# A change to a kernel

A Trainium2 kernel in Tile for eight cores. Each change is traced through the code before it is run; then its result is given, and at the end why.

## The inputs

From the reference program:

~~~python
D_MODEL = 2048
BATCH = 1
SEQ = 256
DEPTH = 1
N_MEM = 256
D_MIX = D_MODEL
D_CONV = 3 * D_MIX // 8
D_POOL = 3 * D_MIX // 8
D_XATT = D_MIX // 4
CONV_HEAD_DIM = 128
CONV_HEADS = D_CONV // CONV_HEAD_DIM
CONV_WIDTH = 3
POOL_WINDOWS = (2, 4, 8, 16)
POOL_GROUPS = len(POOL_WINDOWS)
POOL_GROUP_DIM = D_POOL // POOL_GROUPS
XATT_HEADS = 4
XATT_HEAD_DIM = D_XATT // XATT_HEADS
D_FF = ((8 * D_MODEL // 3 + 255) // 256) * 256
FFN_CONV_WIDTH = 3
D_IN = 3 * D_CONV + D_POOL + D_XATT
EPS = 1e-6
HEAD_DIM = 128
MIX_WIDTH = D_MODEL
A_HEADS = MIX_WIDTH // (2 * HEAD_DIM)
B_HEADS = MIX_WIDTH // (2 * HEAD_DIM)
A_WIDTH = A_HEADS * HEAD_DIM
B_WIDTH = B_HEADS * HEAD_DIM
DIFF_DIM = HEAD_DIM // 2
IN_WIDTH = 3 * A_WIDTH + 3 * B_WIDTH
DILATED_CONFIGS = ((128, 1), (512, 4), (2048, 16))
ROPE_THETA = 500000.0
ROPE_FRACTION = 4
D_FF_2 = ((-(-8 * D_MODEL // 3) + 255) // 256) * 256
Q_BLOCK = 128
RMS_EPS = 1e-6
SUBLN_EPS = 1e-5
NEG_INF = -1e30
def setup_float32(seed=0):
    out = dict(first_inputs(seed))
    for name, value in second_inputs(seed + 1).items():
        if name != "x":
            out[name + "_2"] = value
    return out
def setup_float32(seed=0):
    import zlib
    import numpy as np
    out = dict(_drawn_inputs(seed))
    spreads = {}
    factors = {'g_mem': 8.0,
     'ffn_conv_b': 5.265,
     'norm_attn_2': 2.68,
     'subln_2': 5.867,
     'norm_ffn_2': 4.275,
     'norm_final_2': 2.761}
    for name, (base, spread) in spreads.items():
        noise = np.random.default_rng([zlib.crc32(name.encode()), seed]).standard_normal(out[name].shape)
        drawn = base * np.exp(spread * noise) if base else spread * noise
        out[name] = __import__('jax').numpy.asarray(drawn.astype(out[name].dtype))
    for name, factor in factors.items():
        out[name] = (out[name] * factor).astype(out[name].dtype)
    return out
def setup_inputs():
    return {k: jnp.asarray(v).astype(jnp.bfloat16) for k, v in setup_float32(0).items()}
~~~

## The kernel

This version passes the check below. Parts that the changes do not touch are left out, as marked.

~~~python
import math
import numpy as np
import ml_dtypes
from concourse import mybir
import concourse.bass as bass
C = ("core_a", "core_b", "hbm")
BF = mybir.dt.bfloat16
H16 = mybir.dt.float16
F32 = mybir.dt.float32
ALU = mybir.AluOpType
ACTF = mybir.ActivationFunctionType
AX = mybir.AxisListType
D = 2048
T = 128
# ... lines 15 to 29 left out
def _tables():
# ... lines 31 to 34 left out
    rs = np.zeros((128, 2, 256), np.float32)
# ... lines 36 to 57 left out
    mult = (np.abs(q - k) <= 64).astype(np.float64) + ((q - k) % 4 == 0) + ((q - k) % 16 == 0)
# ... lines 59 to 70 left out
    pt = np.zeros((8, 128, 20), np.float32)
# ... lines 72 to 78 left out
def kernel(tc, ins, outs):
    nc = tc.nc
    pid = nc.partition_id()
    V, A, G, PE = nc.vector, nc.scalar, nc.gpsimd, nc.tensor
# ... lines 83 to 96 left out
    def wdma(out, in_, us=1.1):
        i = nc.sync.dma_start(out=out, in_=in_)
        ahead = 0.0
        for prev, c in reversed(hist):
            if ahead >= queued[0]:
                tc.add_manual_dep(i.ins, prev.ins.name,
                                  mybir.DependencyInfo(mybir.DependencyClass.Sync, mybir.DependencyReason.DATA),
                                  reason="pace")
                break
            ahead += c
        hist.append((i, us))
        return i
    def udma(out, in_):
        return nc.sync.dma_start(out=out, in_=in_)
    def sdma(out, in_):
        return nc.scalar.dma_start(out=out, in_=in_)
    def pbig():
        return big.tile([128, 512], F32, name="pb")
    def psm():
        return smp.tile([128, 512], F32, name="ps")
    def ptp(dt=H16):
        return pbig()[:].bitcast(dt)
# ... lines 119 to 123 left out
    pts = per.tile([128, 20], F32, name="pts")
    wdma(cb[:, 0:256], cb_d[:, 0:256])
    identb = cb[:, 0:128]
    identh = per.tile([128, 128], H16, name="identh")
    G.tensor_copy(out=identh[:], in_=identb)
# ... lines 129 to 132 left out
    G.tensor_copy(out=idf[:, 0, :], in_=identb)
    G.memset(idf[:, 1, :], 1.0)
    G.tensor_copy(out=idf[:, 2, :], in_=cb[:, 128:256])
# ... lines 136 to 141 left out
    mixall = [per.tile([128, 8, 320], H16, name=f"mixall{h}") for h in range(2)]
    xall = [per.tile([128, 8, 256], H16, name=f"xall{h}") for h in range(2)]
    x2all = [per.tile([128, 8, 256], H16, name=f"x2all{h}") for h in range(2)]
    rdall = [per.tile([128, 8, 256], H16, name=f"rdall{h}") for h in range(2)]
    stall = [[per.tile([128, 8, 2], F32, name=f"st{i}{h}") for h in range(2)] for i in range(3)]
# ... lines 147 to 149 left out
    def bcast(dst, src, **kw):
        s = sems.pop(0)
        inc = cc.remote_dma_broadcast_einops(dst, src, remote_sem=s, **kw)
        cc.wait_inc(s, inc, acquire=[dst])
    AGP = dict(repeat="R p f -> S p R f")
# ... lines 155 to 159 left out
    cw = per.tile([128, 4, 11], F32, name="cw")
    cwh = per.tile([128, 2, 11], H16, name="cwh")
# ... lines 162 to 168 left out
        G.tensor_tensor(out=out, in0=in_, in1=negh[:, 0:n], op=ALU.pow)
    negh = per.tile([128, 2], F32, name="negh")
    G.memset(negh[:], -0.5)
    def bcast_tok(vec):
        dg = wk.tile([128, 128], F32, name="dg")
        V.tensor_scalar(out=dg[:], in0=identf, scalar1=vec, scalar2=None, op0=ALU.mult)
        ps = psm()
        PE.matmul(ps[:, 0:128], onesf, dg[:], start=True, stop=True)
        rb = wk.tile([128, 128], F32, name="rb", bufs=4)
        A.copy(out=rb[:], in_=ps[:, 0:128])
        return rb
    def warm(n):
        ps = psm()
        for _ in range(n):
            PE.matmul(ps[:], identh[:], UB[:, 0:2, 0:256], start=True, stop=True)
    def table(func):
        tt = wk.tile([128, 1], F32, name="tt", bufs=2)
        A.activation(out=tt[:], in_=negh[:, 0:1], func=func)
    def evac(i, out, in_):
        if i % 2 == 0:
            V.tensor_copy(out=out, in_=in_)
        else:
            A.copy(out=out, in_=in_)
    esE = ExitStack()
    ea = esE.enter_context(tc.sbuf_pool(name="ea", bufs=1))
    rows = {}
    wg = [ffn.tile([128, 2, 1408], BF, name=f"wg{r}") for r in range(8)]
    for nm in ("x0", "x1"):
        rows[nm] = ea.tile([128, D], BF, name="r" + nm, tag="rows", bufs=2)
    rows["m0"] = ea.tile([128, D], BF, name="rm0", bufs=1)
    rows["m1"] = wg[4][:].rearrange("p t c -> p (t c)")[:, 0:D]
    wkv = ea.tile([128, 16, 128], BF, name="wkv")
    w1 = [ea.tile([128, 16, 96], BF, name=f"w1_{g}") for g in range(4)]
    w1q = ea.tile([128, 16, 128], BF, name="w1q")
    gsm = per.tile([128, 64], BF, name="gsm")
    gse = per.tile([128, 32], BF, name="gse")
    cwb = per.tile([128, 4], BF, name="cwb")
    wo1c = ea.tile([96, 8, 256], BF, name="wo1c")
    wo1p = ea.tile([96, 8, 256], BF, name="wo1p")
    wo1a = ea.tile([128, 4, 256], BF, name="wo1a")
    wop = ea.tile([96, 8, 256], H16, name="wop")
    pw = ea.tile([96, 4, 2, 192], BF, name="pw")
    pwT = ea.tile([96, 2, 4, 192], H16, name="pwT")
# ... lines 212 to 218 stand in the diff
    def w1half(w, c0, wid, q):
        src = ins["w_in"][0, :, bass.ds(c0, wid)].rearrange("(p j) c -> p j c", j=16)
        wdma(w[:, 8 * q:8 * q + 8, :], src[:, 8 * q:8 * q + 8, :], 1.46 if wid == 128 else 1.1)
    def gload(i, nm):
# ... lines 223 to 230 stand in the diff
    udma(gse[:, 0:16], ins["g_mem"][0].rearrange("(p j) -> p j", j=16))
    wdma(rows["m0"][:], ins["mem"][0, 0:128, :], 1.56)
    for q in range(2):
        w1half(w1q, (pid // 2) * 128 + 3072, 128, q)
    wdma(rows["m1"][:], ins["mem"][0, 128:256, :], 1.56)
    udma(pts[:], pt_d[bass.ds(pid, 1), :, :].rearrange("o p f -> (o p) f"))
    wdma(wkv[:], ins["w_kv"][0].rearrange("(p j) c -> p j c", j=16), 1.56)
    udma(cwb[0:96, 0:3], ins["conv_w"][0].rearrange("w c -> c w"))
    w1half(w1[3], pid * 96 + 3 * 768, 96, 0)
    udma(psc[:], ins["pool_scale"][0].rearrange("(g b p) -> p g b", g=4, b=2))
    w1half(w1[3], pid * 96 + 3 * 768, 96, 1)
    gload(0, "g_ffn")
    w1half(w1[1], pid * 96 + 768, 96, 0)
    gload(1, "norm_attn_2")
    w1half(w1[1], pid * 96 + 768, 96, 1)
    gload(2, "norm_ffn_2")
    w1half(w1[2], pid * 96 + 2 * 768, 96, 0)
    udma(gsm[:, 38:40], ins["g_final"].rearrange("(p t) -> p t", t=2))
    w1half(w1[2], pid * 96 + 2 * 768, 96, 1)
    udma(gsm[:, 40:41], ins["subln_2"][0].rearrange("(p o) -> p o", o=1))
    w1half(w1[0], pid * 96, 96, 0)
    w1half(w1[0], pid * 96, 96, 1)
    wdma(pw[:], ins["pool_w"][0].rearrange("g (p b) d -> p g b d", b=2), 0.9)
    cload(0)
    wdma(wo1p[:], wo[768:1536, :].rearrange("(r p) c -> p r c", p=96), 1.16)
    cload(1)
# ... lines 257 to 268 stand in the diff
                          reason="behind the exchange")
# ... lines 270 to 280 stand in the diff
    G.tensor_copy(out=gsx[:, 16:32], in_=gse[:, 16:32])
    cwf = per.tile([96, 3], F32, name="cwf")
    def rms_a(row):
        junk = wg[7][:].rearrange("p t c -> p (t c)")[:, 0:D]
        sq = wk.tile([128, 2], F32, name="sq", bufs=4)
        A.activation(out=junk, in_=row, func=ACTF.Square, accum_out=sq[:, 0:1])
        return sq
    def rms_b(sq):
        G.tensor_scalar(out=sq[:, 0:1], in0=sq[:, 0:1], scalar1=1.0 / D, scalar2=1e-6, op0=ALU.mult, op1=ALU.add)
        inv_sqrt(sq[:, 1:2], sq[:, 0:1])
        return sq[:, 1:2]
    def transpose_rows(row, dstT, h, gcol, both=False):
        rv = row.rearrange("k (p j) -> k j p", j=16)
        for b in range(2):
            pt = ptp(BF)
            for j in range(8):
                PE.transpose(pt[:, j * 128:(j + 1) * 128], rv[:, b * 8 + j, :], identb)
            if b == 1 and both:
                for j in range(8):
                    c = gcol + 8 + j
                    A.activation(out=dstT[b][:, j, h * T:(h + 1) * T], in_=pt[:, j * 128:(j + 1) * 128], func=ACTF.Copy, scale=gsx[:, c:c + 1])
                continue
            V.tensor_tensor(out=dstT[b][:, :, h * T:(h + 1) * T],
                            in0=pt.rearrange("p (j t) -> p j t", j=8),
                            in1=gsx[:, gcol + b * 8:gcol + b * 8 + 8].unsqueeze(2).to_broadcast([128, 8, 128]),
                            op=ALU.mult)
    def bcast_tok2(vecs):
        ps = psm()
        for h in range(2):
            dg = wk.tile([128, 128], F32, name="dg")
            V.tensor_scalar(out=dg[:], in0=identf, scalar1=vecs[h], scalar2=None, op0=ALU.mult)
            PE.matmul(ps[:, h * T:(h + 1) * T], onesf, dg[:], start=True, stop=True)
        rb = ea.tile([128, 256], F32, name="rbe", bufs=2)
        A.copy(out=rb[:], in_=ps[:, 0:256])
        return rb
    memT = [wg[5 + b][:].rearrange("p t c -> p (t c)")[:, 0:D].bitcast(H16).rearrange("p (j t) -> p j t", j=8) for b in range(2)]
    xT_ = ea.tile([128, 16, 256], H16, name="xT")
    xT = [xT_[:, 0:8, :], xT_[:, 8:16, :]]
    kvp = ea.tile([128, 256], H16, name="kvp")
# ... lines 320 to 328 stand in the diff
    S2 = ea.tile([96, 272], F32, name="S2")
    S4 = ea.tile([96, 272], F32, name="S4")
    S8 = ea.tile([96, 272], F32, name="S8")
    for t_ in (Ub[:, 0:2], Vb[:, 0:16], S2[:, 0:16], S4[:, 0:16], S8[:, 0:16]):
        G.memset(t_, 0.0)
    pm = [ea.tile([128, 320], H16, name=f"pm{h}") for h in range(2)]
    for h in range(2):
        G.memset(pm[h][96:128, 0:256], 0.0)
    rx, rm = [], []
    for h in range(2):
        q = rms_a(rows[f"x{h}"][:])
        transpose_rows(rows[f"x{h}"][:], xT, h, 16)
        rx.append(rms_b(q))
    sqm = []
    for h in range(2):
        row = rows["m1"] if h else rows["m0"][:]
        sqm.append(rms_a(row))
    psq = pbig()
    transpose_rows(rows["m0"][:], memT, 0, 0)
    zmm("q", psq, 0)
# ... lines 349 to 354 stand in the diff
    kps = pbig()
    for j in range(16):
        PE.matmul(kps[:, 0:256], wkv[:, j, :], memT[j // 8][:, j % 8, :], start=(j == 0), stop=(j == 15))
    rbm = bcast_tok2(rm)
    V.tensor_tensor(out=kvp[:], in0=kps[:, 0:256], in1=rbm[:], op=ALU.mult)
# ... lines 360 to 366 stand in the diff
    rbq = ea.tile([96, 256], F32, name="rbq")
    G.tensor_tensor(out=rbq[:], in0=rb[0:96, :], in1=rb[0:96, :], op=ALU.mult)
    psu = pbig()
    zmm(1, psu, 0)
    qT = ea.tile([128, 256], H16, name="qT")
# ... lines 372 to 378 stand in the diff
    for h in range(2):
        PE.matmul(scs[:, h * 256:(h + 1) * 256], qT[:, h * T:(h + 1) * T], KT[:], start=True, stop=True)
    pt = ptp()
# ... lines 382 to 458 stand in the diff
            for b in range(2):
                PE.matmul(ps[0:96, c * 256:(c + 1) * 256], pwT[:, b, g, c * 96:(c + 1) * 96], wo1p[:, g * 2 + b, :],
                          start=(b == 0), stop=(b == 1))
        evac(g, wop[:, g * 2:g * 2 + 2, :], ps[0:96, :].rearrange("p (c n) -> p c n", c=2))
    V.tensor_copy(out=gsf[:, 32:38], in_=gsm[:, 32:38])
    g_ffn, g_at, g_f2, g_fin1 = gsf[:, 32:34], gsf[:, 34:36], gsf[:, 36:38], gsf[:, 38:40]
    ggat = per.tile([128, 2], F32, name="ggat")
    gsub = per.tile([128, 1], F32, name="gsub")
    ls = per.tile([128, 4], F32, name="ls")
    neglam = ls[:, 3:4]
    def late_small():
        V.tensor_copy(out=gsf[:, 38:41], in_=gsm[:, 38:41])
        G.tensor_tensor(out=ggat[:], in0=g_fin1, in1=g_at, op=ALU.mult)
        G.tensor_scalar(out=gsub[:], in0=gsf[:, 40:41], scalar1=0.8, scalar2=None, op0=ALU.mult)
# ... lines 473 to 475 left out
        G.tensor_tensor(out=lp, in0=lqv[:, :, 0, :], in1=lqv[:, :, 1, :], op=ALU.mult)
        V.tensor_reduce(out=ls[:, 0:2], in_=lp, axis=AX.X, op=ALU.add)
        A.activation(out=ls[:, 0:2], in_=ls[:, 0:2], func=ACTF.Exp)
        V.tensor_tensor(out=ls[:, 2:3], in0=ls[:, 1:2], in1=ls[:, 0:1], op=ALU.subtract)
        V.tensor_scalar(out=ls[:, 3:4], in0=ls[:, 2:3], scalar1=-(0.8 - 0.6 * math.exp(0.0)), scalar2=None, op0=ALU.add)
    last_xp = [None]
    def send_x(h, ps, rg, g_list, dst, fin1=False):
# ... lines 483 to 487 left out
        V.tensor_tensor(out=xs, in0=ps[:, 0:256].rearrange("p (t n) -> p t n", t=2), in1=xs, op=ALU.add)
# ... lines 489 to 494 left out
        for i, src in enumerate(srcs):
            s2 = wk.tile([128, 2, T], BF, name=f"s2_{i}", bufs=2 - i)
            A.activation(out=s2[:], in_=src, func=ACTF.Square)
            sqs.append(s2)
        return sqs
    rgt = per.tile([128, 2, 2, T], F32, name="rgt")
    def res_g(h, g_list):
        G.tensor_tensor(out=rgt[:, h, :, :], in0=resid[:, :, h * T:(h + 1) * T], in1=g_list.unsqueeze(2).to_broadcast([128, 2, T]), op=ALU.mult)
    def send_stats(sqs, sts):
        ps = psm()
        st = wk.tile([128, 2], F32, name="stp", bufs=2)
        for i, s2 in enumerate(sqs):
            for t in range(2):
                PE.matmul(ps[:, i:i + 1], s2[:, t, :], onesb[:], start=(t == 0), stop=(t == 1))
        if len(sqs) == 1:
            V.tensor_copy(out=st[:], in_=ps[:, 0:1].to_broadcast([128, 2]))
        else:
            V.tensor_copy(out=st[:], in_=ps[:, 0:2])
        bcast(sts[:], st[:], **AGP)
    def recv_rstd(sts):
        sm = wk.tile([128, 4], F32, name="rs", bufs=4)
        V.tensor_reduce(out=sm[:, 0:2], in_=sts[:].rearrange("p r s -> p s r"), axis=AX.X, op=ALU.add)
        V.tensor_scalar(out=sm[:, 0:1], in0=sm[:, 0:1], scalar1=1.0 / D, scalar2=1e-6, op0=ALU.mult, op1=ALU.add)
        inv_sqrt(sm[:, 2:3], sm[:, 0:1])
        return sm
    def out1(h):
# ... lines 521 to 542 stand in the diff
    table(ACTF.Silu)
    esE.close()
    la = es.enter_context(tc.sbuf_pool(name="la", bufs=1, reuse_waits="tile"))
    wd = [la.tile([128, 6, 512], BF, name=f"wd{n}") for n in range(4)]
    for n in range(4):
        G.memset(wd[n][64:128, 5, :], 0.0)
    load_down("w_down")
    w2 = [la.tile([128, 8, 2, 128], BF, name=f"w2_{g}") for g in range(4)]
    w2v = la.tile([128, 8, 2, 256], BF, name="w2v")
    wo2 = la.tile([128, 8, 2, 256], BF, name="wo2")
    wi2 = ins["w_in_2"][0]
    for g, c0 in enumerate((0, 1024, 3072, 4096)):
        for t in range(2):
            src = wi2[:, bass.ds(pid * 128 + c0, 128)].rearrange("(r p t) c -> t p r c", r=8, t=2)[t]
            for q in range(2):
                wdma(w2[g][:, 4 * q:4 * q + 4, t, :], src[:, 4 * q:4 * q + 4, :], 0.73)
    for g, c0 in enumerate((2048, 5120)):
        for t in range(2):
            src = wi2[:, bass.ds(pid * 128 + c0, 128)].rearrange("(r p t) c -> t p r c", r=8, t=2)[t]
            for q in range(2):
                wdma(w2v[:, 4 * q:4 * q + 4, t, g * 128:(g + 1) * 128], src[:, 4 * q:4 * q + 4, :], 0.73)
    queued[0] = 1.6
    wdma(cb[:, 256:1024], cb_d[:, 256:1024], 0.6)
    wdma(cb[:, 1024:NCB], cb_d[:, 1024:NCB], 0.6)
    for i in range(2):
        wdma(cf[:, 512 * i:512 * i + 512], cf_d[:, 512 * i:512 * i + 512], 0.8)
    for y in range(2):
        src = ins["w_out_2"][0][y * 1024:(y + 1) * 1024, :].rearrange("(r p) c -> p r c", p=128)
# ... lines 571 to 617 stand in the diff
        nb = j1 - j0
        pv = ps[:, 0:nb * 128].rearrange("p (s t) -> p s t", s=nb)
        rbb = rb[:].unsqueeze(1).to_broadcast([128, nb, T])
        c = wk.tile([128, 4, T], H16, name="cc", bufs=4)
        if conv:
            V.tensor_tensor(out=UB[:, j0:j1, 2 + o:2 + o + T], in0=pv, in1=rbb, op=ALU.mult)
        else:
            V.tensor_tensor(out=c[:, 0:nb, :], in0=pv, in1=rbb, op=ALU.mult)
        yield
        taps = []
        if conv:
            for w, E in ((1, G), (0, G if bi == 1 else V)):
                tp = wk.tile([128, 4, T], H16, name=f"tap{w}", bufs=2)
                E.tensor_tensor(out=tp[:, 0:nb, :], in0=UB[:, j0:j1, w + o:w + o + T],
                                in1=cwh[:, w, j0:j1].unsqueeze(2).to_broadcast([128, nb, T]), op=ALU.mult)
                taps.append(tp)
            for s in range(nb):
                i = j0 + s
                A.activation(out=c[:, s, :], in_=UB[:, i, 2 + o:2 + o + T], func=ACTF.Identity, scale=cw[:, 2, i:i + 1], bias=cw[:, 3, i:i + 1])
        yield
        if conv:
            for w in (1, 0):
                V.tensor_tensor(out=c[:, 0:nb, :], in0=c[:, 0:nb, :], in1=taps[w][:, 0:nb, :], op=ALU.add)
        yield
        sg = wk.tile([64, 4, T], H16, name="sg", bufs=2)
        A.activation(out=sg[:, 0:nb, :], in_=c[0:64, 0:nb, :], func=ACTF.Silu)
        yield
        for odd in range(2):
            n = (nb + 1 - odd) // 2
            V.tensor_tensor(out=act[h][64 * odd:64 * odd + 64, j0 // 2:j0 // 2 + n, :], in0=sg[:, odd:nb:2, :],
                            in1=c[64:128, odd:nb:2, :], op=ALU.mult)
    def down1_mm(ps, h, n, ks):
        for k in ks:
            for q in range(2):
                for t in range(2):
                    s = q * 2 + t
                    PE.matmul(ps[:, s * 128:(s + 1) * 128], wd[n][:, k, q * 256 + t:q * 256 + 256:2], act[h][:, k, :],
                              start=(k == 0 and s == 0), stop=(k == 5), skip_group_check=True)
    def down1(h, mid=None):
        pd = wk.tile([128, 8, 256], H16, name="pd", bufs=1)
        for n in range(4):
            ps = pbig()
            down1_mm(ps, h, n, range(6))
            evac(n, pd[:, 2 * n:2 * n + 2, :], ps[:].rearrange("p (q f) -> p q f", q=2))
            if mid is not None and n >= 1:
                mid(n)
        bcast(rdall[h][:], pd[:], **A2A)
    def red1(h):
        ps = pbig()
        for t in range(2):
# ... lines 668 to 688 stand in the diff
        o = h * T
        raw = la.tile([128, 2, T], H16, name="raw", bufs=3)
        t1 = la.tile([128, 2, T], H16, name="c1", bufs=2)
        t2 = la.tile([128, 2, T], H16, name="c2", bufs=2)
        V.tensor_tensor(out=raw[:], in0=ps[:, 0:256].rearrange("p (y t) -> p y t", y=2),
                        in1=rbt[:].unsqueeze(1).to_broadcast([128, 2, T]), op=ALU.mult)
        G.tensor_tensor(out=t1[:], in0=raw[:], in1=ropec[:, :, o:o + T], op=ALU.mult)
        yield
        pp = pbig()
        for y in range(2):
            PE.matmul(pp[:, y * T:(y + 1) * T], permb[y], raw[:, y, :], start=True, stop=True)
        yield
        V.tensor_tensor(out=t2[:], in0=pp[:, 0:256].rearrange("p (y t) -> p y t", y=2), in1=ropes[:, :, o:o + T], op=ALU.mult)
        V.tensor_tensor(out=QK[:, part:4:2, o:o + T], in0=t1[:], in1=t2[:], op=ALU.add)
    def qk(h, ps, g):
        c = g // 2
        for r in range(8):
            for t in range(2):
                PE.matmul(ps[:, c * 128:(c + 1) * 128], w2[g][:, r, t, :], x2all[h][:, r, t * 128:(t + 1) * 128],
                          start=(r == 0 and t == 0), stop=(r == 7 and t == 1))
    def vmm(h, pv, rs):
        for r in rs:
            for t in range(2):
                PE.matmul(pv[:, 0:256], x2all[h][:, r, t * 128:(t + 1) * 128], w2v[:, r, t, :], start=(r == 0 and t == 0), stop=(r == 7 and t == 1))
    def in2_scale(h):
        sm = wk.tile([128, 8], F32, name="rs2", bufs=2)
        V.tensor_reduce(out=sm[:, 0:2], in_=stall[1][h][:].rearrange("p r s -> p s r"), axis=AX.X, op=ALU.add)
        V.tensor_scalar(out=sm[:, 2:4], in0=sm[:, 0:2], scalar1=1.0 / D, scalar2=None, op0=ALU.mult)
        V.tensor_scalar(out=sm[:, 2:3], in0=sm[:, 2:3], scalar1=1e-6, scalar2=None, op0=ALU.add)
        V.scalar_tensor_tensor(out=sm[:, 3:4], in0=sm[:, 2:3], scalar=1e-6, in1=sm[:, 3:4], op0=ALU.mult, op1=ALU.add)
# ... lines 719 to 721 left out
        A.activation(out=V2[:, h, :], in_=pv[:, 0:256], func=ACTF.Copy, scale=tot)
    def mkdg(r2):
        dg = wk.tile([128, 128], F32, name="dg")
        V.tensor_scalar(out=dg[:], in0=identf, scalar1=r2, scalar2=None, op0=ALU.mult)
# ... lines 726 to 728 left out
        ps = psm()
        PE.matmul(ps[:, 0:128], onesf, dg[:], start=True, stop=True)
        rb2 = wk.tile([128, 128], F32, name="rb", bufs=4)
        A.copy(out=rb2[:], in_=ps[:, 0:128])
        return rb2
    def resid2b(h, rb2, o):
        G.tensor_tensor(out=resid[:, :, o:o + T], in0=yraw[:, :, o:o + T], in1=rb2[:].unsqueeze(1).to_broadcast([128, 2, T]), op=ALU.mult)
# ... lines 736 to 750 left out
    def att2_e(h, ids=(1, 2, 0), only_max=False):
        if not isinstance(aux[h], tuple):
            aux[h] = (wk.tile([128, 16], F32, name="mx2", bufs=2), [], aux[h])
        mx, Ps, scs = aux[h]
# ... lines 755 to 758 left out
    def att2_x(h, ids):
        mx, Ps, scs = aux[h]
        for i in ids:
            P = la.tile([128, 256], F32, name=f"P2_{i}", bufs=2)
# ... lines 763 to 765 left out
        mx, (P1, P2, P0), _ = aux[h]
        Pb = la.tile([128, 2, 256], H16, name="Pb", bufs=2)
        V.reciprocal(out=mx[:, 12:15], in_=mx[:, 8:11])
        V.scalar_tensor_tensor(out=mx[:, 15:16], in0=mx[:, 14:15], scalar=neglam, in1=mx[:, 9:10], op0=ALU.mult, op1=ALU.mult)
        V.scalar_tensor_tensor(out=Pb[:, 1, :], in0=P2[:], scalar=mx[:, 15:16], in1=P1[:], op0=ALU.mult, op1=ALU.add)
        A.activation(out=Pb[:, 0, :], in_=P0[:], func=ACTF.Copy, scale=mx[:, 12:13])
        aux[h] = (mx, Pb)
    def att2_t(h, mid=None):
        mx, Pb = aux[h]
        PT = la.tile([128, 4, 128], H16, name="PT2", bufs=2)
        for y in (1, 0):
            pt = ptp()
            for k in range(2):
                PE.transpose(pt[:, k * 128:(k + 1) * 128], Pb[:, y, k * 128:(k + 1) * 128], identh[:])
            if y == 0 and mid is not None:
                mid()
            evac(1 - y, PT[:, 2 * y:2 * y + 2, :], pt[:, 0:256].rearrange("p (s q) -> p s q", s=2))
        aux[h] = (mx, PT)
    def att2_v(h):
        mx, PT = aux[h]
        pa = pbig()
        for k in range(2):
            PE.matmul(pa[:, 128:256], PT[:, 2 + k, :], V2[:, k, 128:256], start=(k == 0), stop=(k == 1))
        for k in range(2):
            PE.matmul(pa[:, 0:128], V2[:, k, 0:128], PT[:, k, :], start=(k == 0), stop=(k == 1))
        junk = la.tile([128, 128], BF, name="junk2", bufs=2)
        st = wk.tile([128, 4], F32, name="sb2", bufs=2)
        A.activation(out=junk[:], in_=pa[:, 128:256], func=ACTF.Square, scale=mx[:, 13:14], accum_out=st[:, 0:1])
        A.copy(out=pm2[h][:, 0, :], in_=pa[:, 0:128])
        G.tensor_scalar(out=st[:, 0:1], in0=st[:, 0:1], scalar1=1.0 / 128, scalar2=1e-5, op0=ALU.mult, op1=ALU.add)
        inv_sqrt(st[:, 1:2], st[:, 0:1])
        aux[h] = (mx, pa, st)
    def att2_o(h):
        mx, pa, st = aux[h]
        ob = la.tile([128, 128], H16, name="ob", bufs=2)
        V.tensor_scalar(out=ob[:], in0=pa[:, 128:256], scalar1=st[:, 1:2], scalar2=mx[:, 13:14], op0=ALU.mult, op1=ALU.mult)
        pt2 = ptp()
        PE.transpose(pt2[:, 0:128], ob[:], identh[:])
        V.tensor_scalar(out=pm2[h][:, 1, :], in0=pt2[:, 0:128], scalar1=gsub[:], scalar2=None, op0=ALU.mult)
# ... lines 805 to 811 stand in the diff
                for y in range(2):
                    PE.matmul(ps[:, t * 128:(t + 1) * 128], wo2[:, r, y, t::2], mixall[h][:, r, y * 128:(y + 1) * 128], start=(n == 0), stop=(n == 15))
                    n += 1
        sq = send_x(h, ps, rgt[:, h, :, :], g_f2, xall[h])
        A.copy(out=x3b[h][:], in_=resid[:, :, h * T:(h + 1) * T])
        return sq
    hold = []
    rope = {}
    psA = [pbig(), pbig()]
    for g in (1, 3, 0, 2):
        qk(0, psA[g % 2], g)
    r2A, totA = in2_scale(0)
    rbA = bcast_tok(totA)
    for part in (1, 0):
        rope[0, part] = rope_part(0, psA[part], rbA, part)
    hold.append(red1(1))
    next(rope[0, 1])
    next(rope[0, 0])
    pvA = pbig()
    vmm(0, pvA, range(0, 8))
    send_stats(hold[0], stall[1][1])
# ... lines 833 to 836 left out
    psB = [pbig(), pbig()]
# ... lines 838 to 874 left out
    resid2b(0, rb2[0], 0)
    att2_o(0)
    res_g(0, g_f2)
    att2_t(1)
    warm(1)
    att2_v(1)
    warm(4)
    att2_o(1)
    resid2b(1, rb2[1], T)
# ... lines 884 to 896 stand in the diff
        rt = la.tile([128, D], H16, name=f"res3{h}", tag=f"w2_{2 + h}")
        G.memset(rt[:], 0.0)
        pt = ptp()
        for t in range(2):
            PE.transpose(pt[:, t * 128:(t + 1) * 128], x3b[h][:, t, :], identh[:])
        dst = rt[:, bass.ds(pid * 256, 256)].rearrange("k (p t) -> k t p", t=2)
        V.tensor_copy(out=dst, in_=pt[:, 0:256].rearrange("k (t p) -> k t p", t=2))
        return rt
    def down2(h, rt, mid=None):
        for n in range(4):
            ps = pbig()
            for k in range(6):
                PE.matmul(ps[:], act[h][:, k, :], wd[n][:, k, :], start=(k == 0), stop=(k == 5))
            V.tensor_tensor(out=ppd[h][:, n * 512:(n + 1) * 512], in0=ps[:], in1=rt[:, n * 512:(n + 1) * 512], op=ALU.add)
            if n == 1 and mid is not None:
                mid()
            if n == 2 and mid is not None:
                a2a(h, 0, 1536)
        if mid is not None:
# ... lines 916 to 918 left out
    def a2a(h, lo, hi):
        rf = rdall[h][:].rearrange("p r f -> p (r f)")
        bcast(rf[:, lo:hi], ppd[h][:, lo:hi], rearrange="R (S a) f -> S (R a) f")
    finop = [None]
    def fin_mm(h, ps, ns):
        rf = rdall[h][:].rearrange("p r f -> p (r f)")
        for n in ns:
            PE.matmul(ps[:, 0:256], zsel[:, 7 - n:135 - n], rf[:, n * 256:(n + 1) * 256], start=(n == 0), stop=(n == 7))
    def fin(h, ps=None):
        if ps is None:
            ps = pbig()
            fin_mm(h, ps, range(8))
        junk = la.tile([128, 256], BF, name="junk3", bufs=2)
        st = wk.tile([128, 4], F32, name="sf", bufs=2)
        A.activation(out=junk[:], in_=ps[:, 0:256], func=ACTF.Square, accum_out=st[:, 0:1])
        p2 = psm()
        PE.matmul(p2[:, 0:1], m2f, st[:, 0:1], start=True, stop=True)
        V.tensor_scalar(out=st[:, 1:2], in0=p2[:, 0:1], scalar1=1.0 / D, scalar2=1e-6, op0=ALU.mult, op1=ALU.add)
        inv_sqrt(st[:, 2:3], st[:, 1:2])
        finop[0] = V.scalar_tensor_tensor(out=finb[h][:], in0=ps[:, 0:256], scalar=st[:, 2:3], in1=gfin[:], op0=ALU.mult, op1=ALU.mult)
    def gather(h):
        bcast(x2all[h][:].bitcast(BF), finb[h][:], **AGP)
    def store(h):
        fall = x2all[h][:].bitcast(BF)
        ov = outs[0][0, h * 128:(h + 1) * 128, :].rearrange("(r a) (n f) -> (a n) r f", a=16, n=8)
        i = nc.sync.dma_start(out=ov, in_=fall)
        if h == 0:
# ... lines 946 to 952 stand in the diff
    down2(1, rtB, mid=lambda: fin(0))
    gather(0)
    psF = pbig()
    warm(5)
    fin_mm(1, psF, range(6))
    warm(3)
    fin_mm(1, psF, (6, 7))
    fin(1, psF)
# ... lines 961 to 964 left out
~~~

## The check

Each version is built for the chip and then run in the instruction-level simulator with its race detector on. The run must end, and the outputs must be finite and agree with the reference within bounds. A version can fail by a data race, a semaphore race, a deadlock, NaN or inf, wrong values, a read of memory that it has not written, or a refusal by the build. The simulator fills memory that was never written with NaN and refuses most reads of bytes that still belong to an earlier tile. Tile gives a tile its slot at its first write; tiles of one tag take their slots in the order in which the code first writes them, while other ready work may be reordered; a deadlock over slots is found when the kernel is built.

## Change 1, to the kernel above

~~~diff
--- before.py
+++ after.py
@@ -212,7 +212,7 @@
     psc = ea.tile([96, 4, 2], BF, name="psc")
     pscf = per.tile([96, 4, 2], F32, name="pscf")
     xsh = ea.tile([128, 2, 256], BF, name="xsh")
-    cwl = ea.tile([128, 4, 11], BF, name="cwl")
+    cwr = ea.tile([44, 128], BF, name="cwr")
     lqb = ea.tile([128, 4, 64], BF, name="lqb")
     gfin = per.tile([128, 256], BF, name="gfin")
     wo = ins["w_out"][0]
@@ -223,8 +223,9 @@
         udma(gsm[:, 32 + 2 * i:34 + 2 * i], ins[nm][0].rearrange("(p t) -> p t", t=2))
     def cload(s):
         off = pid * 704 + s * 5632
-        udma(cwl[64 * s:64 * s + 64, 0:3, :], ins["ffn_conv_w"][0, :, bass.ds(off, 704)].rearrange("w (p j) -> p w j", j=11))
-        udma(cwl[64 * s:64 * s + 64, 3, :], ins["ffn_conv_b"][0, bass.ds(off, 704)].rearrange("(p j) -> p j", j=11))
+        for w in range(4):
+            src = ins["ffn_conv_w"][0, w, bass.ds(off, 704)] if w < 3 else ins["ffn_conv_b"][0, bass.ds(off, 704)]
+            udma(cwr[11 * w:11 * w + 11, 64 * s:64 * s + 64], src.rearrange("(j m) -> j m", m=64))
     wdma(rows["x0"][:], ins["x"][0, 0:128, :], 1.56)
     udma(gse[:, 16:32], ins["g_mix"][0].rearrange("(p j) -> p j", j=16))
     wdma(rows["x1"][:], ins["x"][0, 128:256, :], 1.56)
@@ -257,12 +258,18 @@
     wdma(wo1c[:], wo[0:768, :].rearrange("(r p) c -> p r c", p=96), 1.16)
     udma(lqb[:], ins["lambda_qk_2"][0].partition_broadcast(128))
     wdma(wo1a[:], wo[1536:2048, :].rearrange("(r p) c -> p r c", p=128), 0.8)
-    def load_up1():
-        for r in range(8):
+    def load_up(nm, parts, after=None):
+        for q in parts:
+            r, (c0, c1) = q % 8, ((0, 256), (256, 704))[q // 8]
             for s in range(2):
-                src = ins["w_up"][0, r * 256:(r + 1) * 256, bass.ds(pid * 704 + s * 5632, 704)].rearrange("(p t) c -> p t c", t=2)
-                for t in range(2):
-                    wdma(wg[r][:, t, s * 704:(s + 1) * 704], src[:, t, :], 0.55)
+                if nm == "w_up":
+                    src = ins[nm][0, r * 256:(r + 1) * 256, bass.ds(pid * 704 + s * 5632 + c0, c1 - c0)]
+                else:
+                    src = ins[nm[s]][0][r * 256:(r + 1) * 256, c0:c1]
+                i = wdma(wg[r][:, :, s * 704 + c0:s * 704 + c1], src.rearrange("(p t) c -> p t c", t=2), (c1 - c0) * 0.00143)
+                if after is not None:
+                    behind(i, after)
+                    after = None
     def behind(i, after):
         tc.add_manual_dep(i.ins, after.ins.name,
                           mybir.DependencyInfo(mybir.DependencyClass.Sync, mybir.DependencyReason.DATA),
@@ -270,11 +277,11 @@
     def load_down(nm, after=None):
         w = ins[nm][0]
         for n in range(4):
-            wv = w[:, n * 512:(n + 1) * 512].rearrange("(m j) c -> m j c", j=11)
-            i = wdma(wd[n][0:64, :, :], wv[:, 0:11:2, :])
+            wv = w[:, n * 512:(n + 1) * 512]
+            i = wdma(wd[n][:, 0:5, :], wv[0:640, :].rearrange("(k p) c -> p k c", p=128), 1.82)
             if after is not None and n == 0:
                 behind(i, after)
-            wdma(wd[n][64:128, 0:5, :], wv[:, 1:11:2, :])
+            wdma(wd[n][0:64, 5, :], wv[640:704, :], 0.2)
     gsf = per.tile([128, 64], F32, name="gsf")
     gsx = per.tile([128, 32], F32, name="gsx")
     G.tensor_copy(out=gsx[:, 0:16], in_=gse[:, 0:16])
@@ -320,9 +327,9 @@
     KT = ea.tile([128, 256], H16, name="KT")
     VTm = ea.tile([128, 256], H16, name="VTm")
     Vm = ea.tile([128, 2, 128], H16, name="Vm")
-    def zmm(g, ps, o):
+    def zmm(g, ps, o, js=range(16)):
         w, m = (w1q, 128) if g == "q" else (w1[g], 96)
-        for j in range(16):
+        for j in js:
             PE.matmul(ps[0:m, o:o + 256], w[:, j, :], xT_[:, j, :], start=(j == 0), stop=(j == 15))
     Ub = ea.tile([96, 258], F32, name="Ub")
     Vb = ea.tile([96, 272], F32, name="Vb")
@@ -349,6 +356,7 @@
     transpose_rows(rows["m1"], memT, 1, 0, True)
     rm = [rms_b(q) for q in sqm]
     G.tensor_copy(out=cwf[:], in_=cwb[0:96, 0:3])
+    G.tensor_copy(out=pscf[:], in_=psc[:])
     G.memset(ptab[:], 1.0)
     G.tensor_scalar(out=ptab[:], in0=ptab[:], scalar1=pts[:, 19:20], scalar2=None, op0=ALU.mult)
     G.tensor_copy(out=ptab[:, 0:16], in_=pts[:, 0:16])
@@ -360,7 +368,6 @@
     bcast(kvall[:], kvp[:], **AGP)
     psv = pbig()
     zmm(3, psv, 0)
-    load_up1()
     att_s = 1.0 / math.sqrt(128.0)
     b0 = 16
     rb = bcast_tok2(rx)
@@ -372,7 +379,15 @@
     V.tensor_tensor(out=qT[:], in0=psq[:, 0:256], in1=rb[:], op=ALU.mult)
     V.tensor_tensor(out=Vb[:, b0:b0 + 256], in0=psv[0:96, 0:256], in1=rb[0:96, :], op=ALU.mult)
     for h in range(2):
-        V.tensor_copy(out=xsh[:, h, :], in_=rows[f"x{h}"][:, bass.ds(pid * 256, 256)])
+        G.tensor_copy(out=xsh[:, h, :], in_=rows[f"x{h}"][:, bass.ds(pid * 256, 256)])
+    V.tensor_tensor(out=S2[:, b0:b0 + 256], in0=Vb[:, b0:b0 + 256], in1=Vb[:, b0 - 1:b0 + 255], op=ALU.add)
+    s16 = ea.tile([96, 256], F32, name="s16")
+    def doubling(i):
+        prev, dst = (S2, S4, S8)[i], (S4[:, b0:b0 + 256], S8[:, b0:b0 + 256], s16[:])[i]
+        sh = 2 << i
+        V.scalar_tensor_tensor(out=dst, in0=prev[:, b0 - sh:b0 - sh + 256], scalar=pts[0:96, 16 + i:17 + i],
+                               in1=prev[:, b0:b0 + 256], op0=ALU.mult, op1=ALU.add)
+    doubling(0)
     V.tensor_copy(out=KT[:], in_=kvall[:, bass.ds(pid // 2, 1), :].rearrange("p o f -> p (o f)"))
     V.tensor_copy(out=VTm[:], in_=kvall[:, bass.ds(pid // 2 + 4, 1), :].rearrange("p o f -> p (o f)"))
     scs = pbig()
@@ -382,77 +397,68 @@
     for k in range(2):
         PE.transpose(pt[:, k * 128:(k + 1) * 128], VTm[:, k * 128:(k + 1) * 128], identh[:])
     A.copy(out=Vm[:], in_=pt[:, 0:256].rearrange("p (k q) -> p k q", k=2))
+    zs1 = ea.tile([96, 256], F32, name="zs1")
+    V.tensor_tensor(out=zs1[:], in0=psu[0:96, 0:256], in1=rbq[:], op=ALU.mult)
     mx = wk.tile([128, 8], F32, name="mx", bufs=1)
     V.tensor_reduce(out=mx[:, 0:2], in_=scs[:].rearrange("p (h k) -> p h k", h=2), axis=AX.X, op=ALU.max)
     V.tensor_scalar(out=mx[:, 2:4], in0=mx[:, 0:2], scalar1=-att_s, scalar2=None, op0=ALU.mult)
     P = ea.tile([128, 2, 256], H16, name="P")
     for h in range(2):
         A.activation(out=P[:, h, :], in_=scs[:, h * 256:(h + 1) * 256], func=ACTF.Exp, bias=mx[:, 2 + h:3 + h], scale=att_s, accum_out=mx[:, 4 + h:5 + h])
-    G.tensor_tensor(out=S2[:, b0:b0 + 256], in0=Vb[:, b0:b0 + 256], in1=Vb[:, b0 - 1:b0 + 255], op=ALU.add)
-    def p_norm():
-        V.reciprocal(out=mx[:, 6:8], in_=mx[:, 4:6])
-        for h in range(2):
-            V.tensor_scalar(out=P[:, h, :], in0=P[:, h, :], scalar1=mx[:, 6 + h:7 + h], scalar2=None, op0=ALU.mult)
-    s16 = ea.tile([96, 256], F32, name="s16")
-    prev = S2
-    for i, sh in enumerate((2, 4, 8)):
-        nx = (S4, S8, None)[i]
-        dst = s16[:] if nx is None else nx[:, b0:b0 + 256]
-        V.scalar_tensor_tensor(out=dst, in0=prev[:, b0 - sh:b0 - sh + 256], scalar=pts[0:96, 16 + i:17 + i],
-                               in1=prev[:, b0:b0 + 256], op0=ALU.mult, op1=ALU.add)
-        prev = nx
-        if i == 1:
-            p_norm()
+    doubling(1)
+    doubling(2)
+    V.reciprocal(out=mx[:, 6:8], in_=mx[:, 4:6])
+    for h in range(2):
+        V.tensor_scalar(out=P[:, h, :], in0=P[:, h, :], scalar1=mx[:, 6 + h:7 + h], scalar2=None, op0=ALU.mult)
     pl = ea.tile([96, 256], F32, name="pl")
     G.tensor_tensor(out=pl[:], in0=s16[:], in1=ptab[0:96, :], op=ALU.mult)
     for h in range(2):
         G.tensor_tensor(out=pm[h][0:96, 128:256], in0=pl[:, h * T:(h + 1) * T], in1=Vb[:, b0 + h * T:b0 + h * T + T], op=ALU.subtract)
-    G.tensor_copy(out=pscf[:], in_=psc[:])
-    zs1 = ea.tile([96, 256], F32, name="zs1")
-    V.tensor_tensor(out=zs1[:], in0=psu[0:96, 0:256], in1=rbq[:], op=ALU.mult)
     psu2 = pbig()
     zmm(2, psu2, 0)
+    psb = pbig()
+    zmm(0, psb, 0, range(0, 8))
     PT = ea.tile([128, 2, 256], H16, name="PT")
     pt = ptp()
     for h in range(2):
         for k in range(2):
             PE.transpose(pt[:, k * 256 + h * 128:k * 256 + (h + 1) * 128], P[:, h, k * 128:(k + 1) * 128], identh[:])
     A.copy(out=PT[:], in_=pt[:, 0:512].rearrange("p (k q) -> p k q", k=2))
+    ptw = []
+    for b in range(2):
+        pt = ptp(BF)
+        for g in range(4):
+            for c in range(2):
+                PE.transpose(pt[0:96, (g * 2 + c) * 96:(g * 2 + c + 1) * 96], pw[:, g, c, b * 96:(b + 1) * 96], identb[0:96, 0:96])
+        ptw.append(pt)
+    for g in range(4):
+        A.activation(out=pwT[:, 1, g, :].rearrange("p (q c) -> p c q", c=2), in_=ptw[1][0:96, g * 192:(g + 1) * 192].rearrange("p (c q) -> p c q", c=2),
+                     func=ACTF.Copy, scale=pscf[:, g, 1:2])
+    zmm(0, psb, 0, range(8, 16))
     V.tensor_tensor(out=Ub[:, 2:258], in0=psu2[0:96, 0:256], in1=zs1[:], op=ALU.mult)
     cv = S4[:, 16:272]
     V.tensor_scalar(out=cv, in0=Ub[:, 2:258], scalar1=cwf[:, 2:3], scalar2=None, op0=ALU.mult)
     V.scalar_tensor_tensor(out=cv, in0=Ub[:, 1:257], scalar=cwf[:, 1:2], in1=cv, op0=ALU.mult, op1=ALU.add)
     V.scalar_tensor_tensor(out=cv, in0=Ub[:, 0:256], scalar=cwf[:, 0:1], in1=cv, op0=ALU.mult, op1=ALU.add)
     V.tensor_tensor(out=cv, in0=cv, in1=rb[0:96, :], op=ALU.mult)
+    pa = psm()
+    for k in range(2):
+        PE.matmul(pa[:, 0:256], Vm[:, k, :], PT[:, k, :], start=(k == 0), stop=(k == 1))
+    for h in range(2):
+        A.copy(out=pm[h][:, 256:320], in_=pa[:, bass.ds((pid % 2) * 64 + h * 128, 64)])
+    for h in range(2):
+        prod = V.tensor_tensor(out=pm[h][0:96, 0:128], in0=psb[0:96, h * T:(h + 1) * T], in1=cv[:, h * T:(h + 1) * T], op=ALU.mult)
+        bcast(mixall[h][:], pm[h][:], **AGP)
+    load_up("w_up", range(0, 3), prod)
     ptx = ptp(BF)
     for h in range(2):
         for t in range(2):
             PE.transpose(ptx[:, (t * 2 + h) * 128:(t * 2 + h + 1) * 128],
                          xsh[:, h, :].rearrange("k (p t) -> k t p", t=2)[:, t, :], identb)
-    psb = pbig()
-    zmm(0, psb, 0)
-    pa = psm()
-    for k in range(2):
-        PE.matmul(pa[:, 0:256], Vm[:, k, :], PT[:, k, :], start=(k == 0), stop=(k == 1))
-    for h in range(2):
-        A.copy(out=pm[h][:, 256:320], in_=pa[:, bass.ds((pid % 2) * 64 + h * 128, 64)])
-    for h in range(2):
-        V.tensor_tensor(out=pm[h][0:96, 0:128], in0=psb[0:96, h * T:(h + 1) * T], in1=cv[:, h * T:(h + 1) * T], op=ALU.mult)
-        bcast(mixall[h][:], pm[h][:], **AGP)
     A.copy(out=resid[:], in_=ptx[:, 0:512].rearrange("p (t n) -> p t n", t=2))
-    for b in range(2):
-        pt = ptp(BF)
-        for g in range(4):
-            for c in range(2):
-                PE.transpose(pt[0:96, (g * 2 + c) * 96:(g * 2 + c + 1) * 96], pw[:, g, c, b * 96:(b + 1) * 96], identb[0:96, 0:96])
-        if b == 0:
-            V.tensor_tensor(out=pwT[:, b, :, :].rearrange("p g (q c) -> p g c q", c=2),
-                            in0=pt[0:96, 0:768].rearrange("p (g c q) -> p g c q", g=4, c=2),
-                            in1=psc[:, :, b].unsqueeze(2).unsqueeze(3).to_broadcast([96, 4, 2, 96]), op=ALU.mult)
-        else:
-            for g in range(4):
-                A.activation(out=pwT[:, b, g, :].rearrange("p (q c) -> p c q", c=2), in_=pt[0:96, g * 192:(g + 1) * 192].rearrange("p (c q) -> p c q", c=2),
-                             func=ACTF.Copy, scale=pscf[:, g, b:b + 1])
+    V.tensor_tensor(out=pwT[:, 0, :, :].rearrange("p g (q c) -> p g c q", c=2),
+                    in0=ptw[0][0:96, 0:768].rearrange("p (g c q) -> p g c q", g=4, c=2),
+                    in1=psc[:, :, 0].unsqueeze(2).unsqueeze(3).to_broadcast([96, 4, 2, 96]), op=ALU.mult)
     for g in range(4):
         ps = pbig()
         for c in range(2):
@@ -521,22 +527,25 @@
         ps = pbig()
         for t in range(2):
             o = ps[:, t * 128:(t + 1) * 128]
-            n = 0
             for r in range(8):
-                PE.matmul(o, wo1c[:, r, t::2], mixall[h][0:96, r, 0:128], start=(n == 0), stop=False)
-                n += 1
+                PE.matmul(o, wo1c[:, r, t::2], mixall[h][0:96, r, 0:128], start=(r == 0 and t == 0), stop=False, skip_group_check=True)
             for a in range(4):
-                PE.matmul(o.rearrange("p (b q) -> p b q", b=2), wo1a[:, a, t::2], mixall[h][:, 2 * a:2 * a + 2, 256:320], start=False, stop=False)
+                PE.matmul(o.rearrange("p (b q) -> p b q", b=2), wo1a[:, a, t::2], mixall[h][:, 2 * a:2 * a + 2, 256:320], start=False, stop=False, skip_group_check=True)
+        for t in range(2):
+            o = ps[:, t * 128:(t + 1) * 128]
             for r in range(8):
-                PE.matmul(o, wop[:, r, t::2], mixall[h][0:96, r, 128:256], start=False, stop=(r == 7))
+                PE.matmul(o, wop[:, r, t::2], mixall[h][0:96, r, 128:256], start=False, stop=(r == 7), skip_group_check=True)
         return send_x(h, ps, rgt[:, h, :, :], g_ffn, xall[h])
     for h in range(2):
         res_g(h, g_ffn)
     sqA = out1(0)
+    load_up("w_up", range(3, 16), last_xp[0])
     sqB = out1(1)
     send_stats(sqA, stall[0][0])
-    G.tensor_copy(out=cw[:], in_=cwl[:])
-    G.tensor_copy(out=cwh[:], in_=cwl[:, 0:2, :])
+    ptc = psm()[:].bitcast(BF)
+    PE.transpose(ptc[:, 0:44], cwr[:], identb[0:44, 0:44])
+    A.copy(out=cw[:], in_=ptc[:, 0:44].rearrange("p (w j) -> p w j", w=4))
+    G.tensor_copy(out=cwh[:], in_=cw[:, 0:2, :])
     late_small()
     for h in range(2):
         res_g(h, ggat[:])
@@ -571,47 +580,48 @@
         for i in range(2):
             wdma(wo2[:, 4 * i:4 * i + 4, y, :], src[:, 4 * i:4 * i + 4, :], 0.8)
     BANKS = ((0, 4), (4, 8), (8, 11))
-    def up(xin, sts, conv, lag, hooks, rbat):
-        psA = [pbig() for _ in BANKS]
-        psB = [pbig() for _ in BANKS]
-        def mm(ps, bi, h, r):
+    def up(xin, sts, conv, lag, send):
+        ps = [[pbig(), pbig()] for _ in BANKS]
+        rbs = [None, None]
+        def mm(bi, h, r):
             j0, j1 = BANKS[bi]
-            for s in range(j1 - j0):
+            for j in range(j0, j1):
                 for t in range(2):
-                    PE.matmul(ps[:, s * 128:(s + 1) * 128], wg[r][:, t, j0 + s::11], xin[h][:, r, t * 128:(t + 1) * 128],
+                    s = j - j0
+                    PE.matmul(ps[bi][h][:, s * 128:(s + 1) * 128],
+                              wg[r][:, t, :].rearrange("p (s c) -> p s c", s=2)[:, :, j * 64:(j + 1) * 64],
+                              xin[h][:, r, t * 128:(t + 1) * 128],
                               start=(r == 0 and t == 0 and s == 0), stop=(r == 7 and t == 1), skip_group_check=True)
-        rbs = [None, None]
-        for i in range(8 + lag):
-            if i < 8:
-                for bi in range(3):
-                    mm(psA[bi], bi, 0, i)
-            if i >= lag:
-                for bi in range(1 if conv else 3):
-                    mm(psB[bi], bi, 1, i - lag)
-            if i in hooks:
-                hooks[i]()
-            if i in rbat:
-                h = rbat.index(i)
-                rbs[h] = bcast_tok(recv_rstd(sts[h])[:, 2:3])
-        seq = [(psA[bi], bi, 0) for bi in range(3)] + [(psB[bi], bi, 1) for bi in range(3)]
-        if conv:
-            for bi in (1, 2):
-                for r in range(8):
-                    mm(psB[bi], bi, 1, r)
+        def bank(bi, lg, hooks={}):
+            for i in range(8 + lg):
+                if i < 8:
+                    mm(bi, 0, i)
+                if i >= lg:
+                    mm(bi, 1, i - lg)
+                if i in hooks:
+                    hooks[i]()
+        def rstd(h):
+            rbs[h] = bcast_tok(recv_rstd(sts[h])[:, 2:3])
         st = []
-        for n in range(len(seq) + 2):
-            if n < len(seq):
-                ps, bi, h = seq[n]
-                st.append(post(ps, bi, h, rbs[h], conv))
+        def step(n):
+            if n < 6:
+                bi, h = n // 2, n % 2
+                st.append(post(ps[bi][h], bi, h, rbs[h], conv))
                 next(st[n])
-            if 1 <= n <= len(seq):
+            if 1 <= n <= 6:
                 next(st[n - 1])
             if n >= 2:
                 next(st[n - 2])
-            if n < len(seq):
+            if n < 6:
                 next(st[n])
             if n >= 2:
                 next(st[n - 2], None)
+        bank(0, lag, {2: send, 7 + lag: lambda: rstd(0)})
+        step(0)
+        bank(1, 2, {1: lambda: rstd(1)})
+        bank(2, 8)
+        for n in range(1, 8):
+            step(n)
     def post(ps, bi, h, rb, conv):
         o = h * T
         j0, j1 = BANKS[bi]
@@ -668,21 +678,13 @@
             for r in range(8):
                 PE.matmul(ps[:, t * T:(t + 1) * T], identh[:], rdall[h][:, r, t * T:(t + 1) * T], start=(r == 0), stop=(r == 7))
         return send_x(h, ps, rgt[:, h, :, :], ggat[:], x2all[h], fin1=True)
-    up(xall, stall[0], True, 2, {2: lambda: send_stats(sqB, stall[0][1])}, (5, 7))
+    up(xall, stall[0], True, 5, lambda: send_stats(sqB, stall[0][1]))
     down1(0)
     hold = []
     down1(1, mid=lambda n: hold.append(red1(0)) if n == 1 else send_stats(hold[0], stall[1][0]) if n == 2 else None)
     queued[0] = 1.6
-    def load_up2(rs, after=None):
-        for r in rs:
-            for s, nm in enumerate(("w_gate_2", "w_up_2")):
-                src = ins[nm][0][r * 256:(r + 1) * 256, :].rearrange("(p t) c -> p t c", t=2)
-                for t in range(2):
-                    i = wdma(wg[r][:, t, s * 704:(s + 1) * 704], src[:, t, :], 0.55)
-                    if after is not None:
-                        behind(i, after)
-                        after = None
-    load_up2(range(0, 5))
+    UP2 = ("w_gate_2", "w_up_2")
+    load_up(UP2, range(0, 12))
     QK = la.tile([128, 4, 256], H16, name="QK")
     V2 = la.tile([128, 2, 256], H16, name="V2")
     def rope_part(h, ps, rbt, part):
@@ -805,7 +807,7 @@
         bcast(mixall[h][:, :, 0:256], pm2[h][:].rearrange("p y t -> p (y t)"), **AGP)
     x3b = [la.tile([128, 2, T], H16, name=f"x3b{h}") for h in range(2)]
     def out2(h):
-        ps = psm() if h else pbig()
+        ps = pbig()
         for t in range(2):
             n = 0
             for r in range(8):
@@ -884,13 +886,12 @@
     res_g(1, g_f2)
     table(ACTF.Silu)
     sqA = out2(0)
-    load_up2(range(5, 8), last_xp[0])
-    def second_out():
-        hold.append(out2(1))
-        load_down("w_down_2", last_xp[0])
-        for a in range(16):
-            udma(gfin[a * 8:(a + 1) * 8, :], ins["norm_final_2"].rearrange("(n f) -> n f", n=8))
-        send_stats(sqA, stall[2][0])
+    load_up(UP2, range(12, 16), last_xp[0])
+    sqB = out2(1)
+    load_down("w_down_2", last_xp[0])
+    for a in range(16):
+        udma(gfin[a * 8:(a + 1) * 8, :], ins["norm_final_2"].rearrange("(n f) -> n f", n=8))
+    send_stats(sqA, stall[2][0])
     ppd = [la.tile([128, D], H16, name=f"ppd{h}", tag=f"w2_{h}") for h in range(2)]
     finb = [la.tile([128, 256], BF, name=f"finb{h}") for h in range(2)]
     def res3(h):
@@ -946,7 +947,7 @@
             tc.add_manual_dep(i.ins, finop[0].ins.name,
                               mybir.DependencyInfo(mybir.DependencyClass.Sync, mybir.DependencyReason.DATA),
                               reason="behind the last exchange")
-    up(xall, stall[2], False, 4, {0: second_out, 2: lambda: send_stats(hold[-1], stall[2][1])}, (5, 7))
+    up(xall, stall[2], False, 8, lambda: send_stats(sqB, stall[2][1]))
     rtA = res3(0)
     rtB = res3(1)
     down2(0, rtA)
~~~

### Trace

1. Hunks in order.
 - `cwl` becomes `cwr` [44,128]; `cload` makes four loads per half.
 - `load_up` replaces `load_up1`/`load_up2`, writing `wg` in column parts.
 - `load_down` takes rows as `(k p)`.
 - `zmm` gains `js`.
 - The `pscf` copy moves up; the early `load_up1()` goes.
 - `xsh` moves to G; S2 moves to V; `doubling` replaces the loop.
 - `zs1`, `psb`, the `pw` transposes and `ptx` are reordered (tag `pb`).
 - `out1` opens one accumulation per bank.
 - `cw` comes from a PE transpose through a `ps` bank.
 - `up` runs bank by bank with new weight columns.
 - `out2(1)` leaves the hook and always uses `pbig`.

2. Conv table. For w=0..3, `cwr[11*w:11*w+11, 64*s:64*s+64]` receives channel j*64+m at row 11w+j, column 64s+m. Rows reach 44 and columns reach 128, so every byte is written. The transpose takes K=44 with `identb[0:44, 0:44]` and gives bf16 [128,44] in PSUM, an even count with unit step, so the paired 2-byte write the Trainium skill describes for PE transposes lands in place. ScalarE may read bf16 from PSUM; `cw[64s+m, w, j]` follows. `cwh` now reads SBUF `cw` on G, so G does not touch PSUM. No printed reader of `cwl` remains.

3. Does the weight column order agree with that table? For j=0, `rearrange("p (s c) -> p s c", s=2)[:, :, 0:64]` picks columns 0..63 and 704..767, giving output partitions 0..63 for s=0 and 64..127 for s=1. For j=10 it is 640..703 and 1344..1407. Output partition 64s+m is therefore channel j*64+m of half s, matching `cw`. The stationary operand now has two free dimensions, 2 by 64, making 128 columns. That is a legal step/count pattern by the Trainium skill's account of operands; partitions still come from dim 0.

4. Down weights. `post` puts j=2k+odd at partitions 64*odd+m, index k, so channel is 128k+p. `wv[0:640].rearrange("(k p) c -> p k c", p=128)` gives row 128k+p for k=0..4; rows 640..703 go to partitions 0..63, k=5. Partitions 64..127 of k=5 keep the memset zeros, because neither load touches them. The second layer's loads keep plain channel order for both gate and up, so the same identity holds.

5. `load_up` coverage. q=0 gives r=0, columns 0:256; q=7 gives r=7, 0:256; q=8 gives r=0, 256:704; q=15 gives r=7. `range(0,3)` plus `range(3,16)` is 0..15, and `range(0,12)` plus `range(12,16)` likewise. Bank 0 needs columns 0..255 of each half, banks 1 and 2 need 256..703. All are loaded in program order before `up`. `wg[4]` to `wg[7]` also serve as `m1`, `memT` and junk; the q=4..7 loads now come after `out1(0)`, and the aliases are views of the same tiles, so Tile tracks the overlap.

6. Can the loads behind `prod` or `last_xp[0]` close a cycle on the sync queue? `prod` needs `psb`, `cv` and w1 loads, all issued earlier on that queue. The exchange of `mixall` is emitted before the load. `last_xp[0]` is set in omitted lines of `send_x`; a None is guarded by `if after is not None`. `behind` is defined before the first call. Nothing awaited is queued behind these loads.

7. Front arithmetic. `doubling(0)` uses S2, S4, shift 2; `doubling(1)` S4, S8, shift 4; `doubling(2)` S8, `s16`, shift 8. These are the old steps. `cv` overwrites S4 only after `doubling(1)` on the same engine, with Tile tracking. Vb is written before S2 reads it, and `b0-1=15` lies in the memset margin. `pts`, `psc` and `cwb` loads precede their readers. G's copy of `xsh` reads SBUF with a dynamic free offset; its partitions are ordinary.

8. PSUM slots in the front. First-write order is psu, scs, pt, psu2, psb, pt, ptw0, ptw1, ptx, then four `ps`. The pool size is omitted, though `up` before the change needed six live `pb` tiles. With six, ptw0 takes psu's turn, freed by `zs1`, which precedes it and needs only `rbq`. The first g tile follows psu2, freed by Ub. The next follows psb, freed by `prod`, whose inputs Vm, PT and psu2 were issued earlier. The fourth follows ptw0, freed by V's pwT. No release depends on a later tile. The split `zmm(0)` starts at j=0 and stops at j=15 in its own bank; intervening transposes hit other banks, so its written bits survive.

9. `out1` bits. Only r=0, t=0 starts. That clears the whole bank's bits per the Trainium skill, so t=1, r=0 overwrites columns 128..255. The wo1a and wop matmuls then add to both halves. No second start wipes the half-done t=0 sum. M is 128 throughout, so quadrants are full, and `skip_group_check` is set on all three.

10. `up`. With lag 5, bank 0 runs i=0..12 and hook 12 fires; with lag 8, i=0..15 and hook 15 fires. Bank 1, lag 2, i=0..9, fires hook 1; bank 2 runs 0..15. First-write order is h0,h1 per bank, like the tile calls. `step(0)` has rbs[0]; `step(1)` runs after rstd(1). Steps 0..7 exhaust all six generators, as the old eight trips did. Are UB columns 128 and 129 present for h=1? n=2bi writes h0 before n=2bi+1 reads. The hooks use only `ps` tiles, each drained by a copy.

11. Second layer. `sqB = out2(1)` precedes `send_stats(sqA)`; `s2_0` has two slots, as `out1` needs. Both `pb` tiles drain through `send_x` before `up` fills six. Exchange order stays x0, x1, stats0, stats1, so `sems.pop(0)` pairs alike. `load_down` waits by tile tracking for `down1`.

12. Space: `cwr` is 256 B per partition against 88 B, a small growth; the total cannot be formed.

13. Weighing: every changed index pairs with its partner, and no cycle or unowned read appeared. The riskiest new access is the stationary slice `[:, :, j * 64:(j + 1) * 64]`, closed by its matching row 128k+p in `load_down` and row 11w+j in `cwr`. What remains uncertain is a builder limit on that two-dimensional stationary pattern or the omitted space total. The forecast is a pass.

Verdict before the run: it passes the check (chance of passing: 80 in 100).

### Result

The version was refused by the build.

~~~text
AssertionError: matmul: the stationary operand (lhsT) lowers to [[2816, 128], [704, 2], [1, 64]], which must be a [K, M] pattern with exactly one free dimension (got 3 dims including the partition dim); slice or rearrange lhsT so its free dims merge (the compiler back end: "RHS AP can only have one free dimension")
~~~

## Trying a fix

The build refuses the weight operand of the matmul in `up`. In the message, 2816 is the row of `wg[r]`, 2 * 1408 elements, over 128 partitions; 704 with count 2 steps between the halves s, and 1 with count 64 walks the channels of one j. Since 64 * 1 is not 704, the two free dimensions cannot merge. The old slice `j0 + s::11` was one run of 128 because 64 * 11 = 704. The new line `rearrange("p (s c) -> p s c", s=2)[:, :, j * 64:(j + 1) * 64]` set the fault off. The repair can place column 64s+m of each j at one step. Storing it at j*128 + s*64 + m in `load_up` does so for both layers and keeps channel j*64+m for `cwr` and `load_down`. Other printed stationary slices have one free dimension.

~~~diff
--- before.py
+++ after.py
@@ -267,8 +267,11 @@
                 else:
                     src = ins[nm[s]][0][r * 256:(r + 1) * 256, c0:c1]
-                i = wdma(wg[r][:, :, s * 704 + c0:s * 704 + c1], src.rearrange("(p t) c -> p t c", t=2), (c1 - c0) * 0.00143)
-                if after is not None:
-                    behind(i, after)
-                    after = None
+                sv = src.rearrange("(p t) c -> p t c", t=2)
+                for t in range(2):
+                    dv = wg[r][:, t, 2 * c0:2 * c1].rearrange("p (j s m) -> p j s m", s=2, m=64)
+                    i = wdma(dv[:, :, s, :], sv[:, t, :].rearrange("p (j m) -> p j m", m=64), (c1 - c0) * 0.000715)
+                    if after is not None:
+                        behind(i, after)
+                        after = None
     def behind(i, after):
         tc.add_manual_dep(i.ins, after.ins.name,
@@ -590,5 +593,5 @@
                     s = j - j0
                     PE.matmul(ps[bi][h][:, s * 128:(s + 1) * 128],
-                              wg[r][:, t, :].rearrange("p (s c) -> p s c", s=2)[:, :, j * 64:(j + 1) * 64],
+                              wg[r][:, t, j * 128:(j + 1) * 128],
                               xin[h][:, r, t * 128:(t + 1) * 128],
                               start=(r == 0 and t == 0 and s == 0), stop=(r == 7 and t == 1), skip_group_check=True)
~~~

Each stationary slice is now 128 contiguous columns. Part one fills columns 0 to 511 and part two 512 to 1407, each with both halves, so every byte that `up` reads is loaded. Splitting by t keeps each DMA at three dimensions, at the price of 64 loads per layer and 128-byte runs. Space is unchanged. The refusal came before later checks, so the omitted pool sizes and the reordered front could still hide a second fault. Chance of passing: 77 in 100.

The patched version was refused by the build.

~~~text
ValueError: Not enough space for pool "ea" with 78.8125 kb per partition, max_allocated=0 in MemoryType.SB. There was 78.75 kb per partition left
Pool allocated at kernel.py:193
~~~

### A second try, on top of the first

The first try met its message: the stationary operand is no longer refused, and a space fault that it hid now shows. Pool `ea` asks for 78.8125 kb per partition and 78.75 kb is left, so it is 0.0625 kb, 64 bytes, too large. The first patch added no tile. `cwl` took 4 * 11 * 2 = 88 bytes, padded to 96; the change's `cwr` takes 128 * 2 = 256. Those 160 bytes are the only growth printed in `ea`, and step 12 left the total open. The repair must give back 64 bytes. `rbq` has one printed reader, the product written to `zs1`, both [96, 256] in F32, and all lines between are printed. Writing that product into `rbq` saves 1024 bytes and keeps the new table.

~~~diff
--- before.py
+++ after.py
@@ -401,6 +401,5 @@
         PE.transpose(pt[:, k * 128:(k + 1) * 128], VTm[:, k * 128:(k + 1) * 128], identh[:])
     A.copy(out=Vm[:], in_=pt[:, 0:256].rearrange("p (k q) -> p k q", k=2))
-    zs1 = ea.tile([96, 256], F32, name="zs1")
-    V.tensor_tensor(out=zs1[:], in0=psu[0:96, 0:256], in1=rbq[:], op=ALU.mult)
+    V.tensor_tensor(out=rbq[:], in0=psu[0:96, 0:256], in1=rbq[:], op=ALU.mult)
     mx = wk.tile([128, 8], F32, name="mx", bufs=1)
     V.tensor_reduce(out=mx[:, 0:2], in_=scs[:].rearrange("p (h k) -> p h k", h=2), axis=AX.X, op=ALU.max)
@@ -439,5 +438,5 @@
                      func=ACTF.Copy, scale=pscf[:, g, 1:2])
     zmm(0, psb, 0, range(8, 16))
-    V.tensor_tensor(out=Ub[:, 2:258], in0=psu2[0:96, 0:256], in1=zs1[:], op=ALU.mult)
+    V.tensor_tensor(out=Ub[:, 2:258], in0=psu2[0:96, 0:256], in1=rbq[:], op=ALU.mult)
     cv = S4[:, 16:272]
     V.tensor_scalar(out=cv, in0=Ub[:, 2:258], scalar1=cwf[:, 2:3], scalar2=None, op0=ALU.mult)
~~~

Pool `ea` falls to 77.8125 kb, under the 78.75 kb left. The product goes element by element over its own input, as `cv` already does, and `Ub` then reads the same values, ordered by Tile. No other pool grows. The build has now passed the tracing of every instruction at least as far as the operand checks, but slots, races and values of the reordered kernel have not yet been run. Chance of passing: 82 in 100.

The patched version passed the check.

The run confirms that one-step slices are accepted and that `ea` fits after 1024 bytes are saved; slots, races and values pass too. The patched version was not run on a chip. The patch cures both faults for the check. It gives up wide loads: 32 per layer become 64, in runs of 64 elements, and `zs1` no longer has a tile of its own.

## Why change 1 failed

Two rules decide the case, and both come from the builder's messages. DoubleRow apart, a stationary operand must have exactly one free dimension once its free dims have merged, and a pool must fit in the bytes left per partition.

Before the change, the slice with step 11 ran evenly across both halves of the row, since a half holds a whole number of such steps. The smaller `cwl` kept `ea` within its space. The shape refusal came first and hid the space fault.

On a chip. The build refuses this version, so no program exists and nothing reaches a chip.

The trace in hindsight. Step 3 went wrong. It computed the shape correctly, "2 by 64", then closed with "That is a legal step/count pattern by the Trainium skill's account of operands". That account covers operands in general: later dims are element steps along the partition. It does not settle how many free dimensions the builder accepts in a stationary operand, so the ruling was assumed. Every stationary slice whose tile is printed in the passing kernel has one free dimension, for example `wo1c[:, r, t::2]`, while some moving operands have more, such as `UB[:, 0:2, 0:256]`. That contrast was a hint, not proof.

Step 13 named this slice as riskiest and left a builder limit open, yet called it closed by matching indices, which bear on values and not on legality.

Step 12 saw the growth of `cwr` and left the total open, which was fair with pools omitted. It called the growth small, but the second run showed that it was enough to overfill `ea`. A saving such as writing the product into `rbq` was within reach of the printed lines.

Step 8 has a slip: it gives Vm and PT as inputs of `prod`, whose operands are `psb` and `cv`; Vm and PT feed `pa`. It decides nothing.

Step 6 closes too broadly with "Nothing awaited is queued behind these loads": the loads of `load_down` are queued behind them, and `down1` waits for those. What the cycle question needs is only that neither `prod` nor `last_xp[0]` waits for a load queued behind its own. This decides nothing either.

To carry over. When it also enlarges a tile in a pool whose spare room is unknown, look for bytes to give back, however small the growth.
